# A change to a kernel

A Trainium2 kernel in raw Bass. Each change is traced through the code before it is run; then its result is given, and at the end why.

## The inputs

From the reference program:

~~~python
D_MODEL = 1024
BATCH = 1
SEQ = 256
DEPTH = 2
DN_HEADS = 8
DN_DK = 128
DN_DV = 128
DN_CONV = 4
DN_CHUNK = 64
SB_HEADS = 8
SB_DH = 64
SB_BLOCK = 128
D_FF = 3584
N_EXPERTS = 8
TOP_K = 2
MOE_BLOCK = 128
EPS = 1e-6
N_DENSE = (DEPTH + 1) // 2
N_MOE = DEPTH // 2
N_BRANCH = 2
DN_QK = DN_HEADS * DN_DK
DN_V = DN_HEADS * DN_DV
SB_W = SB_HEADS * SB_DH
_WIDTHS = (2 * DN_QK + DN_V, DN_V, DN_HEADS, DN_HEADS, SB_W, SB_W, SB_W, N_BRANCH * D_MODEL)
IN_COLS = sum(_WIDTHS)
SPLIT_AT = tuple(int(s) for s in np.cumsum(_WIDTHS)[:-1])
N_A_LAYERS = DEPTH // 2
N_B_LAYERS = DEPTH - N_A_LAYERS
D_FF_2 = 2816
RMS_EPS = 1e-6
S5_GROUP_CH = 16
S5_GROUPS = D_MODEL // S5_GROUP_CH
S5_STATE = 64
DT_MIN = 0.001
DT_MAX = 0.1
N_HEADS = 16
HEAD_DIM = D_MODEL // N_HEADS
N_KV_HEADS = 4
Q_PER_KV = N_HEADS // N_KV_HEADS
CMP_LEN = 32
CMP_STRIDE = 16
CMP_HIDDEN = 2 * HEAD_DIM
SEL_LEN = 64
SEL_TOPN = 8
WIN = 512
WIN_QB = 128
SEL_QB = 64
N_BRANCH_2 = 3
ATTN_SCALE = HEAD_DIM ** -0.5
def setup_inputs(seed=0):
    out = dict(first_inputs(seed))
    for name, value in second_inputs(seed + 1).items():
        if name != "x":
            out[name + "_2"] = value
    return out
def setup_inputs(seed=0):
    import zlib
    import numpy as np
    out = dict(_drawn_inputs(seed))
    spreads = {}
    factors = {'dn_out_norm': 4.417,
     'router_b': 4.964,
     'ffn1_norm_2': 4.886,
     'mix_norm_2': 6.028,
     'ffn2_norm_2': 5.365,
     's5_a_re_2': 64.0,
     's5_a_im_2': 2.705,
     's5_log_dt_2': 2.775,
     's5_b_re_2': 3.764,
     's5_b_im_2': 3.806,
     's5_c_re_2': 3.769,
     's5_c_im_2': 3.762,
     'kv_norm_2': 8.0,
     'k_norm_cmp_2': 36.566,
     'k_norm_slc_2': 8.0,
     'k_norm_win_2': 8.0,
     'cmp_pos_k_2': 8.0,
     'q_norm_2': 8.0,
     'cmp_pos_v_2': 8.0}
    for name, (base, spread) in spreads.items():
        noise = np.random.default_rng([zlib.crc32(name.encode()), seed]).standard_normal(out[name].shape)
        drawn = base * np.exp(spread * noise) if base else spread * noise
        out[name] = __import__('jax').numpy.asarray(drawn.astype(out[name].dtype))
    for name, factor in factors.items():
        out[name] = (out[name] * factor).astype(out[name].dtype)
    return out
~~~

## The kernel

This version passes the check below. Parts that the changes do not touch are left out, as marked.

~~~python
from contextlib import ExitStack
import concourse.bass as bass
from concourse import mybir
import numpy as np
F32 = mybir.dt.float32
U32 = mybir.dt.uint32
F32R = mybir.dt.float32r
ALU = mybir.AluOpType
ACT = mybir.ActivationFunctionType
AX = mybir.AxisListType.X
P = 128
TOK = 256
NT = TOK // P
D = 1024
KT = D // P
# ... lines 16 to 24 left out
QH = 16
# ... lines 26 to 28 left out
RING = 6
UNIT = 2048
TWO_PI = 2 * np.pi
def columns(spec):
    at, out = 0, {}
    for name, width in spec:
# ... lines 35 to 38 left out
CC = columns([("ident", 128), ("ones", 128), ("half_ones", 128), ("upper", 128), ("lower_strict", 128),
              ("key_after", 128), ("level0_lower", 128), ("level", 7 * 128), ("stick_mask", 384), ("iota", 8),
              ("cmp_add", NT * NCMP), ("cmp_mul", NT * NCMP), ("onehot", 511)])
PC = columns([("c", 8), ("ada_b", 96), ("norm_mix", 16), ("norm_ffn", 16), ("conv_w", 192), ("dn_out_norm", 2),
# ... lines 43 to 47 left out
LATER = 40
FIRST = 8
UN = columns([("ada0", FIRST), ("w_in0", 30), ("up0", 6), ("w_out0", 4), ("ffn", 3 * BLK1),
# ... lines 51 to 53 left out
NUNITS = UN["width"] + LATER
# ... lines 55 to 61 left out
def program(nc, A):
    ctx = ExitStack()
    with ctx:
        def sb(name, cols, dt=F32):
            return ctx.enter_context(nc.sbuf_tensor(name, [P, cols], dt))
        sems = {}
        def sem(name):
            if name not in sems:
                sems[name] = ctx.enter_context(nc.semaphore(name))
            return sems[name]
# ... lines 72 to 82 left out
        def at(name, count, stage=0, total=None):
            return sem(name), stage * (TOTAL[name] if total is None else total) + count
        with ExitStack() as plain:
            ring = [plain.enter_context(nc.sbuf_tensor(f"ring{r}", [P, UNIT], F32)) for r in range(RING)]
        ring_low = [sb(f"ring_low{r}", UNIT, F32R) for r in range(RING)]
        X = sb("x", KT * TOK)
        CON = sb("constants", CC["width"])
        PAR = sb("parameters", PC["width"])
        WORK = 28160
        HB, FSB, FGB = WORK, WORK + 2048, WORK + 3072
        with nc.sbuf_tensor("before_gathered", [P, 8192], F32), nc.sbuf_tensor("gathered", [P, 8192], F32) as GATHERED:
            pass
        with nc.sbuf_tensor("big", [P, WORK], F32) as BIG, nc.sbuf_tensor("tail", [P, 4096], F32) as TAIL:
            pass
        PARTS = sb("parts", WORK, F32R)
        TAIL_PARTS = sb("tail_parts", 4096, F32R)
        H = TAIL[:, 0:KT * TOK]
        FS = TAIL[:, 2048:3072]
        FG = TAIL[:, 3072:4096]
        RS = sb("inverse_rms", TOK)
        LNB = sb("log_mean_square", TOK)
        EPSB = sb("epsilon", 2)
        MOD = sb("modulation", 96)
        ADA_C = sb("silu_c", 8)
        NSC = sb("norm_scale", 8)
# ... lines 108 to 110 left out
        bank = [PS[:, b * 512:(b + 1) * 512] for b in range(8)]
# ... lines 112 to 117 left out
        def con(name, width=128, extra=0, p0=0, pn=P):
            return CON[p0:p0 + pn, CC[name] + extra:CC[name] + extra + width]
        def par(name, width, extra=0, p0=0, pn=P):
            return PAR[p0:p0 + pn, PC[name] + extra:PC[name] + extra + width]
        ident = con("ident")
        ones = con("ones")
# ... lines 124 to 132 left out
        ZB, VT = CONV + 2048, HB + 1024
        SP = (FSB, CONV + 5120, SBQ, SBQ + 768)
# ... lines 135 to 147 left out
        QB, OB, LG, PT, CPT = 0, 2048, 4096, 10240, HB
# ... lines 149 to 157 left out
        def big(off, width, p0=0, pn=P):
            if off >= WORK:
                return TAIL[p0:p0 + pn, off - WORK:off - WORK + width]
            return BIG[p0:p0 + pn, off:off + width]
        def parts(off, width):
            if off >= WORK:
                return TAIL_PARTS[:, off - WORK:off - WORK + width]
            return PARTS[:, off:off + width]
        def w_high(room, n):
            return room[n % 2]
        def h_high(room):
            return room[2]
        ROOM = ROOM_MIX = (SLOT["E"], SLOT["D"], SLOT["F"])
# ... lines 171 to 176 left out
        SPLITS, SPLIT_BLOCKS = {}, {}
        splits = blocks_before = 0
        for name, count in (("w_in0", 0), ("ffn", BLK1), ("w_in1", 0), ("ffn1_0", BLK2), ("ffn2_0", BLK2), ("ffn1_1", BLK2),
                            ("ffn2_1", BLK2)):
            SPLITS[name], SPLIT_BLOCKS[name] = splits, blocks_before
            splits += 3 * count if count else PROJECTIONS
            blocks_before += count
        INPUTS = {name: i for i, name in enumerate(SPLITS)}
        def unit_role(p):
            return (p % 2, p // 2) if p < 4 else (2, 0) if p == 4 else ((p - 5) % 3, 2 + (p - 5) // 3)
        def turned(area, b):
            return parts(area + b % 2 * 512 + TOK, TOK)
        MOE = UN["moe"]
# ... lines 190 to 198 left out
            return (blocks - 3) // 2
        tab_dram = A["tab"]
        HID = (6 * 512, 7 * 512 + 384)
        MIX_UNITS = 12
# ... lines 203 to 208 stand in the diff
                return s, big(ADA_SLOTS[0][s], UNIT), (n // 2 + 1 if s == 0 else n // 2 + 1 if n < 10 else n - 4)
            m = n - MIX_UNITS
            s = m % 4
            return s, big(ADA_SLOTS[1][s], UNIT), (5, 7, 0, 0)[s] + m // 4 + 1
        def ada_sum(n):
# ... lines 214 to 217 left out
            return (big(27648, TOK), big(27904, TOK), RS[:, :], LNB[:, :], SM[:, 960:960 + TOK], big(FSB, TOK))[n]
# ... lines 219 to 225 left out
            stage_no[who] = stage_no.get(who, 0) + 1
            eng.drain().then_inc(sem("stage_done"), 1)
            eng.wait_ge(sem("stage_done"), 4 * stage_no[who])
        stage = ctx.enter_context(nc.Block())
# ... lines 230 to 242 stand in the diff
                    sp.wait_ge(sem("unit_done"), m * RING + (r + 1 - RING))
                    sp.dma_start(ring[r][:, :], A["wall"][m * RING + (r + LATER)]).then_inc(sem(f"loaded{r}"), 16)
            for n in range(whole * RING, MOE):
                sp.wait_ge(sem("unit_done"), n - RING + 1)
                sp.dma_start(ring[n % RING][:, :], A["wall"][n + LATER]).then_inc(sem(f"loaded{n % RING}"), 16)
            def pair_half(q, i, unit, k_half):
                r = (MOE + q) % RING
                sp.wait_ge(sem("unit_done"), i * 84 + (MOE + q - RING + 1))
                sp.dma_start(view(ring[r], 0, [[1024, 2], [1, 1024]]),
                             A["wall"][bass.ds(i * 84 + (unit + LATER), 2), :, k_half * 1024:(k_half + 1) * 1024]
                             .rearrange("u p c -> p u c")).then_inc(sem(f"loaded{r}"), 16)
            def expert_units(i, e):
                for b in range(BLK1):
# ... lines 256 to 264 left out
                    sp.wait_ge(sem("unit_done"), i * 84 + (MOE + q + 2 - RING + 1))
                    sp.dma_start(ring[r][:, :], A["wall"][i * 84 + (here + w2_at(b) + LATER)]).then_inc(sem(f"loaded{r}"), 16)
            pair_half(0, 0, MOE, 0)
            pair_half(1, 0, MOE, 1)
            with sp.Fori(0, EXPERTS // 2 - 1) as i:
# ... lines 270 to 275 left out
            for n in range(rest, first * RING):
                sp.wait_ge(sem("unit_done"), n - RING + 1)
                sp.dma_start(ring[n % RING][:, :], A["wall"][n + LATER]).then_inc(sem(f"loaded{n % RING}"), 16)
            units = UN["width"]
            whole = units // RING
            with sp.Fori(first, whole) as m:
                for r in range(RING):
                    sp.wait_ge(sem("unit_done"), m * RING + (r + 1 - RING))
                    sp.dma_start(ring[r][:, :], A["wall"][m * RING + (r + LATER)]).then_inc(sem(f"loaded{r}"), 16)
            for n in range(whole * RING, units):
                sp.wait_ge(sem("unit_done"), n - RING + 1)
                sp.dma_start(ring[n % RING][:, :], A["wall"][n + LATER]).then_inc(sem(f"loaded{n % RING}"), 16)
            for b in range(4):
                sp.wait_ge(sem("result"), b + 1)
                sp.dma_start(A["out"][:, b * 512:(b + 1) * 512], X[:, b * 512:(b + 1) * 512]).then_inc(sem("stored"), 16)
            sp.wait_ge(sem("stored"), 64)
        @stage.tensor
        def _(pe):
            def arrived(n, more=0):
                pe.wait_ge(sem(f"loaded{n % RING}"), more * 16 + 16 * (n // RING + 1))
            def tile(n, k):
                return ring[n % RING][:, k * P:(k + 1) * P]
            def cols_unit(n, dst, kt=KT, tiles=2, src=H, rounds=0, width=TOK, src_off=0, normed=None):
                arrived(n, rounds)
                for t in range(tiles):
                    for k in range(kt):
                        if normed is not None and t == 0:
                            pe.wait_ge(*at("normed", k + 1, normed))
                        mm = pe.matmul(dst(t), tile(n, k * tiles + t),
                                       src[:, src_off + k * width:src_off + (k + 1) * width],
                                       start=(k == 0), stop=(k == kt - 1))
                mm.then_inc(sem("unit_done"), 1)
            def half(b, t):
                return bank[b][:, t * TOK:(t + 1) * TOK]
            def norm(i, b):
                for t in range(KT):
                    if t % 2 == 0:
                        pe.wait_ge(*at("norm_sq", t // 2 + 1, SUMMED.index(i)))
                    mm = pe.matmul(half(b, 0), ones, big(SQ0 + t * TOK, TOK), start=(t == 0), stop=(t == KT - 1))
                mm.then_inc(sem("norm_sum"), 1)
            def ada():
                for n in range(FIRST):
# ... lines 318 to 327 stand in the diff
                    for t in range(2):
                        c = col + 2 * n + t
                        mm = pe.matmul(o[:, c:c + 1], ada_sum(first + n)[:, t * P:(t + 1) * P], ones[:, 0:1], start=True, stop=True)
                mm.then_inc(sem("ada_summed"), 1)
            def product(o, high, low, in_high, in_low, start, stop, **kw):
# ... lines 333 to 335 left out
            def cols_split(n, dst, room, first=None):
                for t in range(2):
                    for k in range(KT):
                        if first is not None and t == 0 and k % 2 == 0:
                            pe.wait_ge(*at("h_low", k // 2 + 1, INPUTS[first]))
                        c = (k * 2 + t) * P
                        mm = product(dst(t), parts(w_high(room, n) + c, P), ring_low[n % RING][:, c:c + P],
# ... lines 343 to 356 stand in the diff
                        pe.wait_ge(sem("w_low"), i * RING + (SPLITS[f"w_in{l}"] + u + 1))
                        cols_split(UN[f"w_in{l}"] + u, lambda t: half(u, t), ROOM_MIX, f"w_in{l}" if u == 0 else None)
                for p in range(18, PROJECTIONS):
                    pe.wait_ge(sem("evac"), l * 30 + p + 1)
                    pe.wait_ge(sem("w_low"), SPLITS[f"w_in{l}"] + p + 1)
                    cols_split(UN[f"w_in{l}"] + p, lambda t: half(p % RING, t), ROOM_MIX)
                    if 20 <= p < 24:
                        qk_sums(l, p - 20)
            def qk_sums(l, j):
                pe.wait_ge(*at("qk_sq", j // 2 + 1, l, 2))
                for c in range(2):
                    if j:
                        pe.wait_ge(*at("qk_log", 2 * j + c - 1, l, 8))
                    pe.matmul(bank[6 + c][:, :], ones, big(SLOT["A"] + (2 * j + c) * 512, 512), start=True, stop=True)\
                        .then_inc(sem("qk_sum"), 1)
            def qkc(which, h, n):
# ... lines 373 to 378 stand in the diff
                for b in range(4):
                    pe.matmul(bank[b][:, :], ones, big(SLOT["A"] + b * 512, 512), start=True, stop=True).then_inc(sem("gr"), 1)
                pe.wait_ge(*at("qk_normed", 2, l, 2))
                pe.wait_ge(*mixer("cum_read", l))
# ... lines 383 to 452 left out
                def o_sum(b):
                    pe.wait_ge(*at("o_sq", b + 1, l, 4))
                    pe.matmul(bank[4 + b][:, :], ones, big(SLOT["E"] + b * 512, 512), start=True, stop=True).then_inc(sem("o_sum"), 1)
# ... lines 456 to 543 left out
            def down(n, par2, first=False, rounds=0):
# ... lines 545 to 550 left out
                mm.then_inc(sem("unit_done"), 1)
            def slots_up(i, q, k_half, block, xh, xl):
# ... lines 553 to 560 left out
                mm.then_inc(sem("unit_done"), 1)
            def slots_down(i, q, block, b, acc):
# ... lines 563 to 572 left out
                mm.then_inc(sem("unit_done"), 1)
# ... lines 574 to 604 left out
            def dense_up(i, q, block):
# ... lines 606 to 613 left out
                mm.then_inc(sem("unit_done"), 2)
# ... lines 615 to 633 left out
            def ffn_split(name, blocks, base, room):
                n, sp0, b0 = UN[name], SPLITS[name], SPLIT_BLOCKS[name]
                def step(p, i=0):
# ... lines 637 to 642 left out
                    pe.wait_ge(sem("w_low"), i * RING + (sp0 + p + 1))
                    if which < 2:
                        if b > 1:
                            pe.wait_ge(sem("gated"), i * 2 + (base + b - 1))
                        cols_split(n + p, lambda t: half(2 * (b % 2) + which, t), room, name if p == 0 else None)
                    else:
                        pe.wait_ge(sem("g_low"), i * 2 + (b0 + b + 1))
                        def out(o, f):
                            c = (f * KT + o) * P
                            g = (b % 2) * 512 + f * TOK
                            return product(half(4 + o // 2, o % 2), parts(w_high(room, n + p) + c, P),
                                           ring_low[r][:, c:c + P], parts(FSB + g, TOK), parts(FGB + g, TOK),
                                           p == 4 and f == 0 and o % 2 == 0, True, skip_group_check=True)
# ... lines 656 to 667 left out
                        mm.then_inc(sem("unit_done"), 1)
                for p in range(5):
                    step(p)
                with pe.Fori(0, loop_rounds(blocks)) as i:
                    for p in range(5, 11):
                        step(p, i)
                for p in range(5 + 6 * loop_rounds(blocks), 3 * blocks):
# ... lines 675 to 684 stand in the diff
                    pe.wait_ge(*at("qk_log", 8, l, 8))
                    ada_later(0, MIX_UNITS, bank[7], 64)
                delta(l)
                combine(l)
                norm(2 * l + 1, 7)
# ... lines 690 to 692 left out
                pe.wait_ge(*at("normed", 8, 3))
                for n in range(NT):
                    for k in range(KT):
                        mm = pe.transpose(bank[4 + 2 * n + k // 4][:, (k % 4) * P:(k % 4 + 1) * P],
                                          H[:, k * TOK + n * P:k * TOK + (n + 1) * P], ident)
                mm.then_inc(sem("hn_ps"), 1)
                for n in range(NT):
                    for k in range(KT):
                        mm = pe.matmul(bank[0][:, n * 8:n * 8 + 8], H[:, k * TOK + n * P:k * TOK + (n + 1) * P],
                                       par("router_w", 8, k * 8), start=(k == 0), stop=(k == KT - 1))
# ... lines 703 to 706 left out
                pe.matmul(bank[5][:, 8:16], ones, SM[:, MASK:MASK + 8], start=True, stop=False)
                pe.matmul(bank[5][:, 8:16], upper, SM[:, MASK + 8:MASK + 16], start=False, stop=True)
                for n in range(NT):
                    pe.matmul(bank[5][:, 16:24], ones, SM[:, MASK + 8 * n:MASK + 8 * n + 8], start=(n == 0), stop=(n == NT - 1))
                pe.matmul(bank[5][:, 128:256], ones, upper, start=True, stop=True).then_inc(sem("places"), 1)
                for half_e in range(2):
                    pe.wait_ge(sem("gate_diag"), half_e + 1)
                    for b in range(2):
                        mm = pe.matmul(bank[1 + 2 * half_e + b][:, :], ones, big(GD + half_e * 1024 + b * 512, 512), start=True, stop=True)
# ... lines 716 to 720 left out
                with pe.Fori(0, EXPERTS // 2) as i:
                    for j in range(2):
                        pe.wait_ge(sem("gather_low"), i * 2 + (j + 1))
                        pe.wait_ge(sem("gather_high"), i * 2 + (j + 1))
                        for k in range(KT):
                            for n in range(NT):
                                mm = pe.matmul(bank[4 + 2 * j + k // 4][:, (k % 4) * P:(k % 4 + 1) * P],
                                               big(HN + n * 1024 + k * P, P), BIG[:, bass.ds(i * 512 + (SEL + j * 256 + n * P), P)],
                                               start=(n == 0), stop=(n == NT - 1))
# ... lines 730 to 752 left out
            pe.wait_ge(*at("normed", 8, 6))
# ... lines 754 to 874 left out
            def weigh_values(i, r, hh):
# ... lines 876 to 881 left out
                pe.matmul(o, big(VN + br * 512 + g * 64, 64), big(pt_at(i, hh), TOK), start=(br == 0 and hh < 2), stop=False,
                          skip_group_check=True)
                mm = pe.matmul(o1, big(VN + br * 512 + 256 + g * 64, 64), big(pt_at(i, hh) + TOK, P), start=False, stop=False,
                               skip_group_check=True)
# ... lines 886 to 924 left out
        def _(ve):
            def lk(ins):
                link(ve, "vector_step", ins)
            def tt(out, a, b, op):
                return ve.tensor_tensor(out, a, b, op)
            def norm_v(i, scale_off, shift, dst=None, split=None, room=ROOM):
                dst = H if dst is None else dst
                def h_low(c):
                    ve.wait_ge(*at("h_high", c + 1, INPUTS[split]))
                    if split[:4] == "w_in":
                        ve.wait_ge(*at("ba", c + 1, i // 2))
                    tt(parts(HB + c * 512, 512), H[:, c * 512:(c + 1) * 512], parts(h_high(room) + c * 512, 512).bitcast(F32),
                       ALU.subtract).then_inc(sem("h_low"), 1)
                if split is not None:
                    w_low(UN[split], SPLITS[split] + 1, room)
                if i in SUMMED:
                    ve.wait_ge(*at("norm_rs", 1, SUMMED.index(i)))
                for t in range(KT):
                    w = NSC[:, t:t + 1] if scale_off is None else par(scale_off[0], 1, scale_off[1] + t)
                    ve.scalar_tensor_tensor(dst[:, t * TOK:(t + 1) * TOK], X[:, t * TOK:(t + 1) * TOK], w, RS[:, :],
                                            ALU.mult, ALU.mult).then_inc(sem("norm_scaled" if shift else "normed"), 1)
                    if split is not None and t % 2 and t > 1:
                        h_low(t // 2 - 1)
                if split is not None:
                    h_low(3)
                    w_low(UN[split] + 1, SPLITS[split] + 2, room)
            def w_low(n, count, room, i=0):
                ve.wait_ge(sem("w_high"), i * RING + count)
                r = n % RING
                tt(ring_low[r][:, :], ring[r][:, :], parts(w_high(room, n), UNIT).bitcast(F32), ALU.subtract)\
                    .then_inc(sem("w_low"), 1)
            def ffn_split_v(name, blocks, base, room, beside=None):
                n, sp0, b0 = UN[name], SPLITS[name], SPLIT_BLOCKS[name]
                def step(p, i=0):
                    which, b = unit_role(p)
                    g = (b % 2) * 512
                    if which == 1:
                        ve.wait_ge(sem("silu"), i * 2 + (base + b + 1))
                        ve.wait_ge(sem("unit_done"), i * RING + (n + p + 1))
# ... lines 964 to 983 left out
            def slots_low(i, q):
                ve.wait_ge(sem("x_high"), i * 84 + (q + 1))
                r = (MOE + q) % RING
                tt(ring_low[r][:, :], ring[r][:, :], parts(slot_at(q), UNIT).bitcast(F32), ALU.subtract).then_inc(sem("x_low"), 1)
# ... lines 988 to 992 left out
            def slots_gate(i, q, block):
                g = block % 2 * 512
                ve.wait_ge(sem("silu"), i * 28 + (BLK1 + block + 1))
                ve.wait_ge(sem("unit_done"), i * 84 + (MOE + q + 1))
                tt(FG[:, g:g + TOK], FS[:, g:g + TOK], bank[block % 2][:, TOK:2 * TOK], ALU.mult).then_inc(sem("gated"), 1)
            def slots_expert_v(i, e):
# ... lines 999 to 1017 left out
                ve.wait_ge(sem("unit_done"), i * 84 + (MOE + last + 1))
# ... lines 1019 to 1032 left out
            def dense_gate(i, q, block):
                g = block % 2 * 512
                ve.wait_ge(sem("silu"), i * 28 + (BLK1 + block + 1))
                ve.wait_ge(sem("unit_done"), i * 84 + (MOE + q + 1))
                tt(FG[:, g:g + 512], FS[:, g:g + 512], bank[2 * (block % 2) + 1][:, :], ALU.mult).then_inc(sem("gated"), 1)
            def dense_expert_v(i, e):
# ... lines 1039 to 1043 left out
                ve.wait_ge(sem("unit_done"), i * 84 + (MOE + last + 1))
# ... lines 1045 to 1061 left out
            a_re, a_im = par("a_re", 32), par("a_im", 32)
# ... lines 1063 to 1072 left out
            lk(ve.tensor_scalar(SM[:, RN:RN + 256], SM[:, RN:RN + 256], magic, None, ALU.subtract))
# ... lines 1074 to 1076 left out
            for part in (p1, p2, p3):
                lk(ve.scalar_tensor_tensor(SM[:, PH:PH + 256], SM[:, RN:RN + 256], -part, SM[:, PH:PH + 256], ALU.mult, ALU.add))
# ... lines 1079 to 1098 left out
            lk(tt(zi, zi, t1, ALU.subtract))
            lk(tt(zi, zi, den, ALU.mult))
            ve.wait_ge(sem("inputs"), 32)
            ve.wait_ge(sem("c_act"), 1)
            def weigh(u, done, rounds):
                ve.wait_ge(sem(f"loaded{u}"), rounds * 16 + 16 * (done // RING + 1))
                if not (isinstance(rounds, int) and done < 2):
                    ve.wait_ge(sem("unit_done"), rounds * RING + (done - 1))
                for k in range(KT):
                    acc = big(ACC + (2 * (u % 2) + k % 2) * TOK, TOK)
                    w = ring[u][:, k * TOK:(k + 1) * TOK]
                    if k < 2:
                        ve.tensor_scalar(acc, w, ADA_C[:, k:k + 1], None, ALU.mult).then_inc(sem("weighted"), 1)
# ... lines 1112 to 1121 stand in the diff
                done = n * WEIGH_OPS
                acc = (ada_sum(n), big(FSB + TOK, TOK) if n < MIX_UNITS else big(ADA_FFN + 28 * TOK, TOK))
                for k in range(KT):
                    if k < 2:
                        if n and k:
# ... lines 1127 to 1135 left out
            def mod_later(times, o, first, width):
                ve.wait_ge(sem("ada_summed"), times)
                lk(tt(MOD[:, first:first + width], o, par("ada_b", width, first), ALU.add))
            FFN_WEIGHS = dict(zip([1, 2, 3, 4, 5, 6] + [p for p in range(7, 39) if (p - 5) % 3 != 1], range(MIX_UNITS, LATER)))
# ... lines 1140 to 1145 stand in the diff
                    ve.wait_ge(*at("bank_out", b + 1, stage))
                else:
                    ve.wait_ge(sem("unit_done"), UN[name] + 3 * blocks)
# ... lines 1149 to 1157 stand in the diff
                lk(ve.reciprocal(SM[:, 0:16], SM[:, 0:16]))
                lk(tt(view(SM, 16, [[8, 2], [1, 8]]), view(bank[6], 8, [[16, 2], [1, 8]]),
                      view(PAR, PC["dt_bias"] + l * 16, [[8, 2], [1, 8]]), ALU.add))
                ve.scalar_tensor_tensor(SM[:, 32:48], SM[:, 16:32], -1.0, SM[:, 16:32], ALU.mult, ALU.max).then_inc(mixer("a_abs", l)[0], 1)
                if l:
                    mod_later(3, bank[7][:, 0:32], 64, 32)
                for p in range(2, 8):
                    w_low(UN[name] + p, SPLITS[name] + p + 1, ROOM_MIX)
# ... lines 1166 to 1186 left out
                for p in range(8, PROJECTIONS):
                    w_low(UN[name] + p, SPLITS[name] + p + 1, ROOM_MIX)
# ... lines 1189 to 1193 left out
                    elif p < 22:
                        x = (p - 20) * 2048
                        ve.wait_ge(*at("conv_silu", p - 19, l, 3))
                        tt(big(SLOT["A"] + x, 2048), big(CONV + x, 2048), big(CONV + x, 2048), ALU.mult).then_inc(sem("qk_sq"), 1)
                    elif p in (23, 24, 28, 29):
                        tap(2, (23, 24, 28, 29).index(p))
                    else:
                        x = (p - 26) * 2048
# ... lines 1202 to 1207 stand in the diff
                    mod_later(1, bank[7][:, 64:88], 16, 24)
                ve.tensor_scalar(RS[:, 0:P], con("upper"), 1.0, 1e30, ALU.subtract, ALU.mult)
                lk(ve.tensor_scalar(RS[:, P:2 * P], con("lower_strict"), 1.0, -1e30, ALU.subtract, ALU.mult))
                def chains(off, count):
# ... lines 1212 to 1217 left out
                for b in range(4):
                    x = b * 512
                    ve.wait_ge(*at("gr", b + 1, l, 4))
                    tt(chains(SLOT["B"] + x, 4), view(bank[b], 0, [[P, 4], [1, P]]), view(SM, 80 + 4 * b, [[1, 4], [0, P]]),
                       ALU.subtract).then_inc(sem("gr_read"), 1)
                    ve.wait_ge(*at("gr_read", b + 1, l, 4))
                    ve.scalar_tensor_tensor(chains(SLOT["C"] + x, 4), chains(SLOT["B"] + x, 4), 0.0, each(RS, P, 4),
                                            ALU.max, ALU.add).then_inc(sem("decay_arg"), 1)
                tt(SM[:, 112:128], SM[:, 96:112], SM[:, 80:96], ALU.subtract).then_inc(mixer("kd_arg", l)[0], 1)
# ... lines 1227 to 1234 left out
                lk(tt(chains(SLOT["E"], 16), chains(SLOT["D"], 16), each(CON, CC["level0_lower"], 16), ALU.mult))
                tt(chains(SLOT["E"], 16), each(CON, CC["ident"], 16), chains(SLOT["E"], 16), ALU.subtract)
                for b in range(4):
                    x = b * 512
                    ve.wait_ge(*at("lt_out", b + 1, l, 4))
                    lk(tt(chains(SLOT["F"] + x, 4), chains(SLOT["C"] + x, 4), each(CON, CC["level"], 4), ALU.mult))
                    tt(chains(SLOT["F"] + x, 4), each(CON, CC["ident"], 4), chains(SLOT["F"] + x, 4), ALU.subtract)\
                        .then_inc(sem("level_init"), 1)
                for s in range(6):
                    for q in range(4):
                        ve.wait_ge(*at("level_p", 4 * s + q + 1, l, 24))
                        x = q * 512
                        if s < 5:
                            tt(big(SLOT["E"] + x, 512), big(SLOT["E"] + x, 512), bank[4 + q % 2][:, :], ALU.subtract)
                        lk(tt(big(SLOT["F"] + x, 512), big(SLOT["F"] + x, 512), bank[6 + q % 2][:, :], ALU.subtract))
                        ve.nop().then_inc(sem("level_t"), 1)
                    if s == 0:
                        ve.scalar_tensor_tensor(chains(SLOT["B"], 16), chains(SLOT["B"], 16), 0.0, each(RS, 0, 16),
                                                ALU.min, ALU.add).then_inc(mixer("u_arg", l)[0], 1)
                    elif s == 1:
                        ve.wait_ge(*mixer("u_exp", l))
                        tt(big(SLOT["B"], 2048), big(SLOT["A"], 2048), big(SLOT["B"], 2048), ALU.mult)
# ... lines 1257 to 1279 left out
                ve.tensor_copy(big(SLOT["A"], 512), bank[0][:, :])
                ve.tensor_copy(big(SLOT["A"] + 512, 512), bank[1][:, :]).then_inc(mixer("vnew0", l)[0], 1)
# ... lines 1282 to 1293 left out
                ve.tensor_copy(big(SLOT["A"] + 1024, 512), bank[4][:, :])
                ve.tensor_copy(big(SLOT["A"] + 1536, 512), bank[5][:, :]).then_inc(mixer("vnew1", l)[0], 1)
# ... lines 1296 to 1313 left out
                for b in range(4):
                    ve.wait_ge(sem("unit_done"), n + b + 1)
                    tt(big(SLOT["D"] + b * 512, 512), bank[b][:, :], big(GATES + b * 512, 512), ALU.mult)
                ve.wait_ge(sem("unit_done"), n + 6)
# ... lines 1318 to 1322 left out
                for t in range(KT):
                    ve.wait_ge(sem("unit_done"), n + t // 2 + 1)
# ... lines 1325 to 1347 left out
                tt(view(SM, 48, [[1, 2]]), view(SM, 17, [[8, 2]]), view(SM, 16, [[8, 2]]), ALU.subtract).then_inc(sem("route_arg"), 1)
# ... lines 1349 to 1413 left out
            def ffn2(name, l, last=False):
                nonlocal norms, done_blocks
                which = name[:4] + "_norm"
                room = ROOM2.get(name, ROOM)
# ... lines 1418 to 1545 left out
            for u in range(6):
                ve.wait_ge(sem("unit_done"), UN["kv"] + u + 1)
# ... lines 1548 to 1603 left out
            def q_scale(u):
# ... lines 1605 to 1610 left out
                ve.scalar_tensor_tensor(q, q, par("q_norm", 1), rs, ALU.mult, ALU.mult).then_inc(sem("q_normed"), 1)
# ... lines 1612 to 1637 left out
            for u in range(4):
                ve.wait_ge(sem("unit_done"), UN["q"] + u + 1)
# ... lines 1640 to 1659 left out
            for i in range(GROUPS):
                if i + 2 < GROUPS:
                    logits_out(i + 2)
                if i == 0:
# ... lines 1664 to 1668 left out
                    for n in range(NT):
                        cn = view(BIG, CP + n * W_, [[NCMP, QH], [1, NCMP]])
                        ins = tt(cn, cn, view(CON, CC["cmp_mul"] + n * NCMP, [[0, QH], [1, NCMP]]), ALU.mult)
# ... lines 1672 to 1679 left out
            for b in range(4):
                ve.wait_ge(sem("unit_done"), UN["w_o"] + b + 1)
                tt(X[:, b * 512:(b + 1) * 512], X[:, b * 512:(b + 1) * 512], bank[b][:, :], ALU.add).then_inc(sem("x_new"), 1)
            ffn2("ffn2_1", 1, last=True)
        @stage.scalar
        def _(se):
            act = se.activation
            def lk(ins):
                link(se, "scalar_step", ins)
            def w_hi(n, room, i=0):
                se.wait_ge(sem(f"loaded{n % RING}"), i * 16 + 16 * (n // RING + 1))
                se.wait_ge(sem("unit_done"), i * RING + (n - 1))
                act(parts(w_high(room, n), UNIT), ring[n % RING][:, :], ACT.Copy).then_inc(sem("w_high"), 1)
            def ffn_split_s(name, blocks, base, room):
                n, b0 = UN[name], SPLIT_BLOCKS[name]
                def step(p, i=0):
                    which, b = unit_role(p)
                    g = (b % 2) * 512
                    if p + 2 < 3 * blocks:
                        w_hi(n + p + 2, room, i)
                    if which == 0:
                        se.wait_ge(sem("unit_done"), i * RING + (n + p + 1))
# ... lines 1702 to 1704 left out
                    if which == 1:
                        se.wait_ge(sem("gated"), i * 2 + (base + b + 1))
                        act(parts(FSB + g, 512), FG[:, g:g + 512], ACT.Copy).then_inc(sem("g_high"), 1)
                for p in range(5):
                    step(p)
                with se.Fori(0, loop_rounds(blocks)) as i:
                    for p in range(5, 11):
                        step(p, i)
# ... lines 1713 to 1719 stand in the diff
                    for c in range(4):
                        if i in UPDATED:
                            se.wait_ge(*at("x_new", c + 1, UPDATED.index(i)))
# ... lines 1723 to 1735 stand in the diff
                        act(H[:, t * TOK:(t + 1) * TOK], H[:, t * TOK:(t + 1) * TOK], ACT.Identity,
                            bias=MOD[:, l * 48 + part * 8 + t:l * 48 + part * 8 + t + 1]).then_inc(sem("normed"), 1)
                    if split is not None and t % 2:
# ... lines 1739 to 1744 stand in the diff
            def slots_high(i, q):
                r = (MOE + q) % RING
                se.wait_ge(sem(f"loaded{r}"), i * (14 * 16) + 16 * ((MOE + q) // RING + 1))
                if q >= 4:
                    se.wait_ge(sem("unit_done"), i * 84 + (MOE + q - 3))
                act(parts(slot_at(q), UNIT), ring[r][:, :], ACT.Copy).then_inc(sem("x_high"), 1)
            def slots_in_high(i, e):
                act(parts(XHL[e % 2][0], 1024), GATHERED[:, bass.ds(i * 2048 + e * 1024, 1024)], ACT.Copy)\
                    .then_inc(sem("xh_high"), 1)
            def expert_silu(i, q, block, width):
                g = block % 2 * 512
                se.wait_ge(sem("unit_done"), i * 84 + (MOE + q + 1))
                se.wait_ge(sem("gated"), i * 28 + (BLK1 + block - 1))
                src = bank[block % 2][:, 0:TOK] if width == TOK else bank[2 * (block % 2)][:, :]
                act(FS[:, g:g + width], src, ACT.Silu).then_inc(sem("silu"), 1)
# ... lines 1760 to 1796 left out
            act(SM[:, 160:192], par("log_dt", 32), ACT.Exp).then_inc(sem("s5_dt"), 1)
# ... lines 1798 to 1802 left out
            act(ADA_C[:, :], par("c", 8), ACT.Silu).then_inc(sem("c_act"), 1)
            se.wait_ge(sem("inputs"), 32)
            se.nop().then_inc(sem("evac"), 6)
            norms = 0
            for l in range(LAYERS):
# ... lines 1808 to 1810 left out
                def evacuate(p, dst):
# ... lines 1812 to 1814 left out
                    se.wait_ge(sem("unit_done"), i * RING + (UN[name] + u + 1))
# ... lines 1816 to 1820 left out
                se.wait_ge(*at("ba", 4, l))
# ... lines 1822 to 1829 left out
                for p in range(12, PROJECTIONS):
# ... lines 1831 to 1835 left out
                    if 20 <= p < 24:
                        for b in (2 * p - 40, 2 * p - 39):
                            se.wait_ge(*at("qk_sum", b + 1, l, 8))
                            act(big(SLOT["A"] + b * 512, 512), bank[6 + b % 2][:, :], ACT.Ln, bias=EPSB[:, 0:1]).then_inc(sem("qk_log"), 1)
                    if p == 22:
                        se.wait_ge(*at("qk_log", 4, l, 8))
                        act(big(SLOT["A"], 2048), big(SLOT["A"], 2048), ACT.Exp, scale=-0.5, bias=EPSB[:, 1:2]).then_inc(sem("qk_rs"), 1)
# ... lines 1843 to 1855 left out
                for b in range(4):
                    se.wait_ge(*at("kk", 5 + b, l, 8))
                    act(big(SLOT["A"] + b * 512, 512), bank[b][:, :], ACT.Copy).then_inc(sem("qk_out"), 1)
# ... lines 1859 to 1876 left out
                def softplus(j):
                    z, sp = big(ZB + j * 768, 768), big(SP[j], 768)
                    lk(act(sp, z, ACT.Abs))
                    lk(act(sp, sp, ACT.Exp, scale=-1.0))
                    act(sp, sp, ACT.Ln, bias=1.0).then_inc(sem("sp_ln"), 1)
# ... lines 1882 to 1934 left out
            def ffn2(name):
                nonlocal norms, done_blocks
                room = ROOM2.get(name, ROOM)
# ... lines 1938 to 1947 left out
            for u in range(4):
                se.wait_ge(sem("unit_done"), UN["glu"] + u + 1)
# ... lines 1950 to 2027 left out
        def _(po):
            def lk(ins):
                link(po, "pool_step", ins)
            po.memset(EPSB[:, 0:1], EPS)
            po.memset(EPSB[:, 1:2], float(-0.5 * np.log(P))).then_inc(sem("eps_set"), 1)
            def ada_load(n):
                s, w, _ = ada_slot(n)
                po.dma_start(w, A["wall"][FIRST + n]).then_inc(sem(f"ada_loaded{s}"), 16)
            for n in range(MIX_UNITS):
                if n < 2:
                    po.wait_ge(sem("unit_done"), FIRST)
# ... lines 2039 to 2041 left out
            for l in range(LAYERS):
                for s in range(6):
                    for q in range(4):
# ... lines 2045 to 2048 left out
                        po.tensor_tensor(view(BIG, LTS + q * 512, [[P, 4], [1, P]]), view(BIG, SLOT["C"] + q * 512, [[P, 4], [1, P]]),
                                         view(CON, CC["level"] + (s + 1) * P, [[0, 4], [1, P]]), ALU.mult).then_inc(sem("level_mask"), 1)
# ... lines 2051 to 2061 left out
            for i, name in enumerate(("b_re", "b_im", "c_re", "c_im")):
                po.dma_start(big(S5RAW + i * 512, 512), A[name]).then_inc(sem("s5_here"), 16)
# ... lines 2064 to 2067 left out
            for i, name in enumerate(("w1_k", "w1_v")):
                po.dma_start(big(W1 + i * 4096, 4096), A[name]).then_inc(sem("w1_here"), 16)
            stage_end(po, "po")
            stage_end(po, "po")
def laid_out(inputs):
# ... lines 2073 to 2085 left out
    wall = np.empty((NUNITS, P, UNIT), np.float32)
    at = 0
# ... lines 2088 to 2130 left out
    par = np.zeros((P, PC["width"]), np.float32)
# ... lines 2132 to 2169 left out
def constants():
    con = np.zeros((P, CC["width"]), np.float32)
# ... lines 2172 to 2197 left out
def build(nc):
    A = {}
    for name, shape in (("wall", (NUNITS, P, UNIT)), ("par", (P, PC["width"])), ("con", (P, CC["width"])), ("x", (P, 2048)),
                        ("b_re", (P, 512)), ("b_im", (P, 512)), ("c_re", (P, 512)), ("c_im", (P, 512)),
                        ("w1_k", (P, 4096)), ("w1_v", (P, 4096))):
        A[name] = nc.dram_tensor(f"in_{name}", shape, F32, kind="ExternalInput").ap()
    A["tab"] = nc.dram_tensor("bias_table", (QH, 384), F32, kind="Internal").ap()
    A["out"] = nc.dram_tensor("out", (P, 2048), F32, kind="ExternalOutput").ap()
# ... lines 2206 to 2215 left out
~~~

## The check

Each version is built for the chip and then run in the instruction-level simulator with its race detector on. The run must end, and the outputs must be finite and agree with the reference within bounds. A version can fail by a data race, a semaphore race, a deadlock, NaN or inf, wrong values, a read of memory that it has not written, or a refusal by the build. The simulator fills memory that was never written with NaN and refuses most reads of bytes that still belong to an earlier tile.

## Change 1, to the kernel above

~~~diff
--- before.py
+++ after.py
@@ -203,6 +203,8 @@
         WEIGH_OPS = 9
         ADA_SLOTS = ((PROJ + 11264, PROJ + 13312), (0, 2048, 4096, 6144))
         ADA_FFN = 8192
+        CON_PARTS = 2 if CC["ones"] else 1
+        ADA_ORDER = (4, 0, 5, 1, 6, 2, 7, 3)
         def ada_slot(n):
             if n < MIX_UNITS:
                 s = 1 if n >= 10 else n % 2
@@ -230,13 +232,18 @@
         @stage.sync
         def _(sp):
             sp.dma_start(PAR[:, :], A["par"]).then_inc(sem("par_here"), 16)
-            sp.dma_start(CON[:, :], A["con"]).then_inc(sem("inputs"), 16)
             sp.dma_start(X[:, :], A["x"]).then_inc(sem("inputs"), 16)
+            c = CC["ones"]
+            sp.dma_start(ones, A["con"][:, c:c + P]).then_inc(sem("inputs"), 16)
             for r in range(RING):
-                sp.dma_start(ring[r][:, :], A["wall"][r]).then_inc(sem(f"loaded{r}"), 16)
+                sp.dma_start(ring[r][:, :], A["wall"][ADA_ORDER[r]]).then_inc(sem(f"loaded{r}"), 16)
             for n in range(RING, 2 * RING):
                 sp.wait_ge(sem("unit_done"), n - RING + 1)
-                sp.dma_start(ring[n % RING][:, :], A["wall"][n if n < FIRST else n + LATER]).then_inc(sem(f"loaded{n % RING}"), 16)
+                sp.dma_start(ring[n % RING][:, :], A["wall"][ADA_ORDER[n] if n < FIRST else n + LATER])\
+                    .then_inc(sem(f"loaded{n % RING}"), 16)
+            if c:
+                sp.dma_start(CON[:, 0:c], A["con"][:, 0:c]).then_inc(sem("con_rest"), 16)
+            sp.dma_start(CON[:, c + P:CC["width"]], A["con"][:, c + P:CC["width"]]).then_inc(sem("con_rest"), 16)
             whole = MOE // RING
             with sp.Fori(2, whole) as m:
                 for r in range(RING):
@@ -318,10 +325,23 @@
                     pe.wait_ge(sem("weighted"), (n + 1) * KT)
                     for t in range(2):
                         for chain in range(2):
-                            mm = pe.matmul(bank[0][:, 2 * n + t:2 * n + t + 1],
+                            mm = pe.matmul(bank[n // 2][:, 2 * (n % 2) + t:2 * (n % 2) + t + 1],
                                            big(ACC + (2 * (n % 2) + chain) * TOK + t * P, P), ones[:, 0:1],
                                            start=(chain == 0), stop=(chain == 1))
                     mm.then_inc(sem("unit_done"), 1)
+                    if n % 2 and n > 1:
+                        beta_gates(0, n - 3)
+                        beta_gates(0, n - 2)
+                beta_gates(0, 6)
+                beta_gates(0, 7)
+            def beta_gates(l, k):
+                pe.wait_ge(*at("normed", k + 1, 2 * l))
+                for n in range(NT):
+                    mm = pe.matmul(bank[6][:, n * 16:n * 16 + 16], H[:, k * TOK + n * P:k * TOK + (n + 1) * P],
+                                   par("w_ba", 16, l * 128 + k * 16), start=(k == 0 and n == 0), stop=(k == KT - 1),
+                                   skip_group_check=True)
+                if k % 2:
+                    mm.then_inc(sem("ba"), 1)
             def ada_later(first, count, o, col):
                 pe.wait_ge(sem("ada_weighed"), (first + count) * WEIGH_OPS)
                 for n in range(count):
@@ -343,14 +363,9 @@
                                      parts(h_high(room) + k * TOK, TOK), parts(HB + k * TOK, TOK), k == 0, k == KT - 1)
                 mm.then_inc(sem("unit_done"), 1)
             def project(l):
-                for k in range(KT):
-                    pe.wait_ge(*at("normed", k + 1, 2 * l))
-                    for n in range(NT):
-                        mm = pe.matmul(bank[6][:, n * 16:n * 16 + 16], H[:, k * TOK + n * P:k * TOK + (n + 1) * P],
-                                       par("w_ba", 16, l * 128 + k * 16), start=(k == 0 and n == 0), stop=(k == KT - 1),
-                                       skip_group_check=True)
-                    if k % 2:
-                        mm.then_inc(sem("ba"), 1)
+                if l:
+                    for k in range(KT):
+                        beta_gates(l, k)
                 with pe.Fori(0, 3) as i:
                     for u in range(RING):
                         pe.wait_ge(sem("evac"), l * 30 + i * RING + u + 1)
@@ -373,6 +388,7 @@
                 return big(CONV + (which * HEADS + h) * TOK + n * P, P)
             def delta(l):
                 pe.wait_ge(sem("evac"), l * 30 + 36)
+                pe.wait_ge(sem("con_rest"), CON_PARTS * 16)
                 pe.wait_ge(*mixer("gu", l))
                 pe.matmul(bank[4][:, 0:16], upper, SM[:, 64:80], start=True, stop=True)
                 pe.matmul(bank[4][:, 16:32], ones, SM[:, 64:80], start=True, stop=True).then_inc(mixer("cum", l)[0], 1)
@@ -675,10 +691,11 @@
                     step(p)
             pe.wait_ge(sem("par_here"), 16)
             pe.wait_ge(sem("inputs"), 32)
+            norm(0, 7)
             ada()
             for l in range(LAYERS):
-                norm(2 * l, 0 if l else 7)
                 if l:
+                    norm(2, 0)
                     ada_later(24, 16, bank[7], 0)
                 project(l)
                 if l == 0:
@@ -1112,10 +1129,6 @@
                     else:
                         ve.wait_ge(sem("weighted"), rounds * (RING * KT) + (done * KT + k - 1))
                         ve.scalar_tensor_tensor(acc, w, ADA_C[:, k:k + 1], acc, ALU.mult, ALU.add).then_inc(sem("weighted"), 1)
-            for u in range(FIRST):
-                weigh(u % RING, u, 0)
-            ve.wait_ge(sem("unit_done"), FIRST)
-            lk(ve.tensor_tensor(MOD[:, 0:2 * FIRST], bank[0][:, 0:2 * FIRST], par("ada_b", 2 * FIRST), ALU.add))
             def weigh_later(n):
                 s, w, loads = ada_slot(n)
                 ve.wait_ge(sem(f"ada_loaded{s}"), 16 * loads)
@@ -1140,6 +1153,33 @@
             def weigh_beside(p):
                 if p in FFN_WEIGHS:
                     weigh_later(FFN_WEIGHS[p])
+            def first_norm(name):
+                def h_low(c):
+                    ve.wait_ge(sem("h_high"), c + 1)
+                    ve.wait_ge(sem("ba"), c + 1)
+                    tt(parts(HB + c * 512, 512), H[:, c * 512:(c + 1) * 512],
+                       parts(h_high(ROOM_MIX) + c * 512, 512).bitcast(F32), ALU.subtract).then_inc(sem("h_low"), 1)
+                for u in range(3):
+                    weigh(u, u, 0)
+                ve.wait_ge(sem("norm_rs"), 1)
+                for j in range(4):
+                    ve.wait_ge(sem("unit_done"), 2 * j + 2)
+                    for part in range(2):
+                        c = 8 * (1 - part) + 2 * j
+                        ins = tt(MOD[:, c:c + 2], bank[j][:, 2 * part:2 * part + 2], par("ada_b", 2, c), ALU.add)
+                    lk(ins)
+                    lk(ve.scalar_tensor_tensor(NSC[:, 2 * j:2 * j + 2], MOD[:, 8 + 2 * j:10 + 2 * j], 1.0,
+                                               par("norm_mix", 2, 2 * j), ALU.add, ALU.mult))
+                    for t in (2 * j, 2 * j + 1):
+                        ve.scalar_tensor_tensor(H[:, t * TOK:(t + 1) * TOK], X[:, t * TOK:(t + 1) * TOK], NSC[:, t:t + 1], RS[:, :],
+                                                ALU.mult, ALU.mult).then_inc(sem("norm_scaled"), 1)
+                    for u in range(3 + 2 * j, min(5 + 2 * j, FIRST)):
+                        weigh(u % RING, u, 0)
+                    if j:
+                        h_low(j - 1)
+                w_low(UN[name], SPLITS[name] + 1, ROOM_MIX)
+                h_low(3)
+                w_low(UN[name] + 1, SPLITS[name] + 2, ROOM_MIX)
             norms = 0
             def x_ready(b, name, blocks, stage):
                 if b < 3:
@@ -1149,9 +1189,12 @@
             def mod(l, part, t=0, w=8):
                 return MOD[:, l * 48 + part * 8 + t:l * 48 + part * 8 + t + w]
             for l in range(LAYERS):
-                lk(ve.scalar_tensor_tensor(NSC[:, :], mod(l, 1), 1.0, par("norm_mix", 8, l * 8), ALU.add, ALU.mult))
                 name = f"w_in{l}"
-                norm_v(norms, None, True, split=name, room=ROOM_MIX)
+                if l:
+                    lk(ve.scalar_tensor_tensor(NSC[:, :], mod(l, 1), 1.0, par("norm_mix", 8, l * 8), ALU.add, ALU.mult))
+                    norm_v(norms, None, True, split=name, room=ROOM_MIX)
+                else:
+                    first_norm(name)
                 norms += 1
                 ve.wait_ge(*mixer("beta_exp", l))
                 lk(ve.tensor_scalar(SM[:, 0:16], SM[:, 0:16], 1.0, None, ALU.add))
@@ -1202,6 +1245,7 @@
                         ve.wait_ge(*at("qk_rs", p - 25, l, 2))
                         tt(big(CONV + x, 2048), big(CONV + x, 2048), big(SLOT["A"] + x, 2048), ALU.mult).then_inc(sem("qk_normed"), 1)
                 ve.wait_ge(*at("qk_normed", 2, l, 2))
+                ve.wait_ge(sem("con_rest"), CON_PARTS * 16)
                 tt(view(BIG, SLOT["A"], [[P, 16], [1, P]]), view(CON, CC["upper"], [[0, 16], [1, P]]),
                    view(SM, 64, [[1, 16], [0, P]]), ALU.mult).then_inc(mixer("gu", l)[0], 1)
                 if l == 0:
@@ -1713,7 +1757,7 @@
                 for p in range(5 + 6 * loop_rounds(blocks), 3 * blocks - 1):
                     step(p)
             def norm_s(i, shift=None, split=None, room=ROOM):
-                if split is not None:
+                if split is not None and i:
                     w_hi(UN[split], room)
                 if i in SUMMED:
                     se.preload_act_table_set("natural_log_exp_and_others")
@@ -1723,13 +1767,15 @@
                         elif i == FINAL_NORM + 1:
                             se.wait_ge(*at("normed", 2 * c + 2, FINAL_NORM))
                         act(big(SQ0 + c * 512, 512), X[:, c * 512:(c + 1) * 512], ACT.Square).then_inc(sem("norm_sq"), 1)
-                if split is not None:
+                if split is not None and i:
                     w_hi(UN[split] + 1, room)
                 if i in SUMMED:
                     se.wait_ge(*at("norm_sum", 1, SUMMED.index(i)))
                     lk(act(LNB[:, :], bank[NORM_BANK[i]][:, 0:TOK], ACT.Ln, bias=EPSB[:, 0:1], scale=1 / D))
                     act(RS[:, :], LNB[:, :], ACT.Exp, scale=-0.5).then_inc(sem("norm_rs"), 1)
                 for t in range(KT):
+                    if i == 0 and t == KT - 2:
+                        w_hi(UN[split], room)
                     if shift is not None:
                         l, part = shift
                         se.wait_ge(sem("norm_scaled"), counts["scaled"] + t + 1)
@@ -1739,6 +1785,8 @@
                         c = t // 2
                         se.wait_ge(*at("normed", t + 1, i))
                         act(parts(h_high(room) + c * 512, 512), H[:, c * 512:(c + 1) * 512], ACT.Copy).then_inc(sem("h_high"), 1)
+                if i == 0:
+                    w_hi(UN[split] + 1, room)
                 if shift is not None:
                     counts["scaled"] += KT
             counts = {"scaled": 0}
~~~

### Trace

1. The diff in order.
   - Constants: `CON_PARTS` and `ADA_ORDER = (4,0,5,1,6,2,7,3)`.
   - sync: the single CON load becomes `ones` on "inputs", plus two pieces on a new "con_rest". The first eight wall units are reordered.
   - tensor: `ada` writes `bank[n // 2]`. `beta_gates` is split out and interleaved with `ada` for layer 0. `norm(0, 7)` moves ahead of `ada()`. `delta` waits on "con_rest".
   - vector: the block of eight weighs and the MOD add is removed. `first_norm` replaces it and `norm_v` for layer 0. A "con_rest" wait precedes the `upper` product.
   - scalar: in `norm_s`, for i == 0, the two `w_hi` calls move to t == 6 and to after the loop.

2. CON split. `ident` has width 128 and is first, so `CC["ones"]` is 128 and `CON_PARTS` is 2. The pieces are columns 0:128, 128:256 and 256 to the end, which cover CON without overlap. "inputs" still totals 32 (X and `ones`). "con_rest" totals 32, and both printed waits ask for 32, the full count of both DMAs. The Trainium skill's DMA page says only the full count proves landing, and no partial count is used here.

3. Does anything read CON outside `ones` before "con_rest"? On PE, `norm(0,7)`, `ada`, `qk_sums` and `ada_later` use `ones`; `delta` waits before `upper`. On DVE the wait precedes `view(CON, CC["upper"]...)`, and `con("upper")`, `lower_strict`, `level0_lower` and `level` come later. Pool's `level` read takes SLOT["C"], which the scalar engine fills from transposes of what the DVE makes after its wait; Pool's own wait lines are left out. The printed reads are covered.

4. Unit order. Old unit n gave MOD columns 2n and 2n+1. Position 0 is now unit 4 (columns 8, 9), position 1 is unit 0 (columns 0, 1), position 6 is unit 7 (14, 15) and position 7 is unit 3 (6, 7). PE puts position n in `bank[n // 2]`, columns 2*(n%2)+t. DVE for j takes part 0 to c = 8+2j from columns 0:2, and part 1 to c = 2j from columns 2:4. For j = 3 that is 14 and 6, which matches. The SP list indexes `ADA_ORDER[n]` for n = 6 and 7 as well, then n + LATER from 8.

5. PSUM. While DVE reads bank j after unit_done >= 2j+2, PE writes bank j+1 or bank 6. ACT reads bank 7 after "norm_sum", with no PE writer there until `qk_sums`. Does `start` in bank 0 clear a live group? Each column's two-chain sum finishes before the next `start`, and the PSUM page says only bits are cleared, not data. Bank 6 has one start at k = 0, n = 0, and nothing else writes it meanwhile, so the interleaved gates keep accumulating. Project unit 0 rewrites bank 0 after w_low >= 1, which DVE issues after all four j reads.

6. Can the interleave hang? PE first runs `norm(0,7)`, which needs only ACT squares of X; ACT no longer has `w_hi` in front, so no cycle forms there. Hand run:
   - DVE weighs 0, 1, 2. weigh(2) needs unit_done 1, from PE position 0 at weighted 8. PE position 1 at weighted 16 gives unit_done 2.
   - j = 0: scaled 2. Then weigh 3 (unit_done 2) and 4 (unit_done 3, PE position 2 at weighted 24). PE position 3 at weighted 32 gives unit_done 4, then gates 0 and 1 need normed 2, from ACT after scaled 2; ba becomes 1.
   - j = 1: unit_done 4, scaled 4. weigh 5 needs 4; weigh 6 needs 5, PE position 4 at weighted 40. loaded0 reaches 32, since SP reloaded after unit_done 1. h_low(0) needs ba 1 and h_high 1.
   - j = 2: unit_done 6, scaled 6. PE after position 5 runs gates 2 and 3 with normed 4, ba 2. weigh 7 needs unit_done 6; h_low(1) needs ba 2.
   - j = 3: unit_done 8, posted before gates 4 and 5. Those need normed 6, available. h_low(2) takes ba 3.

7. The tail. ACT at t = 6 runs `w_hi(8)`: unit_done >= 7 and loaded2 >= 32, and SP loads unit 8 once unit_done is 3. h_high(2) was already posted at t = 5. DVE `w_low(8)` needs w_high 1; h_low(3) needs h_high 4 at t = 7 and ba 4 from gates 6 and 7 with normed 8; `w_low(9)` needs w_high 2, after ACT's loop. No circular wait. The con_rest DMAs sit behind unit_done >= 6 only.

8. H and its low part share bytes (HB is WORK, and TAIL_PARTS is allocated where TAIL was). h_low(c) overwrites chunk c. Its readers are ACT's high copy, closed by h_high, and the gates, closed by ba. DVE's write of chunk j does not touch chunk j-1.

9. Same-engine dependence. MOD part 0 is written by an instruction without an increment; `lk(ins)` waits on part 1. NSC then reads MOD 8+2j. The Trainium skill's VectorE page warns that a same-engine read needs a wait or one intervening op; here there are both, and the PSUM page calls the DVE queue strict FIFO. NSC has its own `lk`. ACT reads shift columns after norm_scaled, posted later than both.

10. ACC reuse. weigh(u) keeps done - 1 on unit_done, so a pair of accumulators is rewritten only after PE read it. Ring slots reload after their unit is done.

11. New overlap in time: squares into SQ0, RS, LNB, H and `h_high` in SLOT["F"] now coincide with weighing into ACC, and the squares may coincide with the DVE's opening S5 arithmetic. Formerly `w_hi(8)`, at unit_done 7, held the squares back. Do these regions meet? The definitions of ACC, SQ0 and SLOT are left out. Formerly, squares could already run beside unit 7's odd accumulators, so that half of ACC was apart from SQ0. The printed S5 scratch lies in SM. Nothing printed shows an overlap.

12. Forecast: counts, indices, banks and the interleave agree. The riskiest new access is h_low overwriting H while gates still run between ada units, closed by `ve.wait_ge(sem("ba"), c + 1)`. The residual risk is a data race through the unprinted placement of ACC, SQ0 or SLOT F. A pass is expected.

Verdict before the run: it passes the check (chance of passing: 75 in 100).

### Result

The version passed the check. It also gave the right result on a Trainium2 chip.

## Why change 1 passed

A near version deadlocked:

~~~text
DeadlockException: Deadlock detected!
simulate(): machine quiescent with 49 timeline(s) still parked — deadlock:
  core 0 I-1199: parked on SemWait { wait: SyncWait { sync_type: semaphore, id: 114, ant_name: Some("weighted"), wait_mode: sem_ge_imm, wait_value: Some(64), wait_reg: None }, receive_overhead_ns: 29 }
  core 0 I-16540: parked on SemWait { wait: SyncWait { sync_type: semaphore, id: 116, ant_name: Some("ba"), wait_mode: sem_ge_imm, wait_value: Some(1), wait_reg: None }, receive_overhead_ns: 7 }
[cut]
~~~

From that version to this one:

~~~diff
--- before.py
+++ after.py
@@ -330,4 +330,17 @@
                                            start=(chain == 0), stop=(chain == 1))
                     mm.then_inc(sem("unit_done"), 1)
+                    if n % 2 and n > 1:
+                        beta_gates(0, n - 3)
+                        beta_gates(0, n - 2)
+                beta_gates(0, 6)
+                beta_gates(0, 7)
+            def beta_gates(l, k):
+                pe.wait_ge(*at("normed", k + 1, 2 * l))
+                for n in range(NT):
+                    mm = pe.matmul(bank[6][:, n * 16:n * 16 + 16], H[:, k * TOK + n * P:k * TOK + (n + 1) * P],
+                                   par("w_ba", 16, l * 128 + k * 16), start=(k == 0 and n == 0), stop=(k == KT - 1),
+                                   skip_group_check=True)
+                if k % 2:
+                    mm.then_inc(sem("ba"), 1)
             def ada_later(first, count, o, col):
                 pe.wait_ge(sem("ada_weighed"), (first + count) * WEIGH_OPS)
@@ -351,12 +364,7 @@
                 mm.then_inc(sem("unit_done"), 1)
             def project(l):
-                for k in range(KT):
-                    pe.wait_ge(*at("normed", k + 1, 2 * l))
-                    for n in range(NT):
-                        mm = pe.matmul(bank[6][:, n * 16:n * 16 + 16], H[:, k * TOK + n * P:k * TOK + (n + 1) * P],
-                                       par("w_ba", 16, l * 128 + k * 16), start=(k == 0 and n == 0), stop=(k == KT - 1),
-                                       skip_group_check=True)
-                    if k % 2:
-                        mm.then_inc(sem("ba"), 1)
+                if l:
+                    for k in range(KT):
+                        beta_gates(l, k)
                 with pe.Fori(0, 3) as i:
                     for u in range(RING):
~~~

The place most exposed to breaking is the loop between weighing and the beta gates. In `first_norm`, the vector engine calls `h_low(j - 1)` inside the j loop, and `h_low` waits on `ve.wait_ge(sem("ba"), c + 1)`. At j = 1 only units 0 to 6 have been weighed, so "weighted" is 7 * 8 = 56. Unit 7 is weighed at j = 2, behind that wait.

The near version raised "ba" only in `project`, after all of `ada()`. There the last trip waits on `pe.wait_ge(sem("weighted"), (n + 1) * KT)`, which is 64. The message shows both ends: I-1199 parked on "weighted" at 64 and I-16540 on "ba" at 1. It names no engine; they are likely the tensor engine at n = 7 and the vector engine in `h_low(0)`.

This version breaks the cycle with `if n % 2 and n > 1:` followed by `beta_gates(0, n - 3)` and `beta_gates(0, n - 2)`. After n = 3 the gates k = 0 and 1 run. They need "normed" 2, which follows from j = 0, and they raise "ba" to 1 before trip 7. `if l:` in `project` keeps layer 0 from running the gates twice.

The deciding rule comes from the code: two engines must not each wait for a post that the other makes only after its own wait.

The trace in hindsight. Step 6 decided it: its hand run has "ba" reach 1 after position 3, and weigh 7 placed at j = 2 ahead of `h_low(1)`; by the code, "weighted" 64 is needed only at position 7. A recount gives the same values.

Step 11 rested on left-out definitions of ACC, SQ0 and SLOT; the race detector reported no overlap there in the simulated run. Step 3 left Pool's wait lines open, and step 9 took `lk` to wait although `link` is not printed; the passing run met no failure at either. The right result on the chip does not by itself prove those orderings.

To carry over. When a consumer's wait moves inside a loop that also feeds the producer, list both engines' waits and posts in order, and check that the awaited post comes before the producer's first need of the loop's later trips.
